# A change to a kernel

A Trainium2 kernel in raw Bass. Each change is traced through the code before it is run; then its result is given, and at the end why.

## The inputs

From the reference program:

~~~python
D_MODEL = 2048
BATCH = 1
SEQ = 256
DEPTH = 1
CHUNK = 64
Q_BLOCK = 128
N_BRANCH = 3
D_RNN = D_MODEL // 2
N_RNN_BLOCKS = 8
RNN_BLOCK = D_RNN // N_RNN_BLOCKS
CONV_WIDTH = 4
LRU_C = 8.0
N_HEADS = 8
HEAD_DIM = 128
D_ATTN = N_HEADS * HEAD_DIM
D_POOL = D_MODEL // 2
POOL_WINDOWS = (2, 4, 8, 16)
N_POOL_GROUPS = 4
POOL_GROUP = D_POOL // N_POOL_GROUPS
D_FF = ((-(-8 * D_MODEL // 3) + 255) // 256) * 256
NORM_EPS = 1e-6
IN_SIZES = (D_RNN, D_RNN, D_ATTN, D_ATTN, D_ATTN, N_HEADS, D_POOL, N_BRANCH * D_MODEL)
D_IN = D_RNN * 2 + D_ATTN * 3 + N_HEADS + D_POOL + N_BRANCH * D_MODEL
MIX_DIM = D_MODEL
RWKV_HEAD = 64
RWKV_DIM = MIX_DIM // 2
RWKV_HEADS = RWKV_DIM // RWKV_HEAD
RWKV_DECAY_LORA = max(32, int(round(1.8 * RWKV_DIM ** 0.5 / 32)) * 32)
RWKV_AAA_LORA = max(32, int(round(1.8 * RWKV_DIM ** 0.5 / 32)) * 32)
RWKV_MV_LORA = max(32, int(round(0.6 * RWKV_DIM ** 0.5 / 32)) * 32)
RWKV_GN_EPS = RWKV_HEAD * 1e-5
RWKV_L2_EPS = 1e-12
GDN_HEAD = 128
def setup_inputs(seed=0):
    out = dict(first_inputs(seed))
    for name, value in second_inputs(seed + 1).items():
        if name != "x":
            out[name + "_2"] = value
    return out
def setup_inputs(seed=0):
    import zlib
    import numpy as np
    out = dict(_drawn_inputs(seed))
    spreads = {}
    factors = {'b_rg': 37.67,
     'b_ig': 23.467,
     'rwkv_w_up_2': 8.0,
     'rwkv_a0_2': 3.591,
     'rwkv_k_k_2': 11.164,
     'rwkv_k_a_2': 2.701,
     'rwkv_r_k_2': 3.451,
     'rwkv_ln_w_2': 2.86,
     'rwkv_ln_b_2': 8.0,
     'gdn_norm_w_2': 3.067}
    for name, (base, spread) in spreads.items():
        noise = np.random.default_rng([zlib.crc32(name.encode()), seed]).standard_normal(out[name].shape)
        drawn = base * np.exp(spread * noise) if base else spread * noise
        out[name] = __import__('jax').numpy.asarray(drawn.astype(out[name].dtype))
    for name, factor in factors.items():
        out[name] = (out[name] * factor).astype(out[name].dtype)
    return out
~~~

## The kernel

This version passes the check below. Parts that the changes do not touch are left out, as marked.

~~~python
from contextlib import ExitStack
import concourse.bass as bass
from concourse import mybir
F32 = mybir.dt.float32
F32R = mybir.dt.float32r
ALU = mybir.AluOpType
ACT = mybir.ActivationFunctionType
AX_X = mybir.AxisListType.X
P = 128
T = 256
D = 2048
KT = D // P
NT = 8
# ... lines 14 to 23 left out
    def __init__(self, before, strips, bodies, sources, ends=None):
# ... lines 25 to 48 left out
def build(nc, a, out):
    ctx = ExitStack()
    with ctx:
        base = -(-nc.sbuf_base // 64) * 64
        RING, XO, HHO, HLO, HO = base, base + 48 * KB, base + 64 * KB, base + 80 * KB, base + 96 * KB
# ... lines 54 to 70 left out
        def bank(b):
            return psum[:, b, :]
# ... lines 73 to 107 left out
        ident = const("ident", [P, P])
        pair_at = const_at[0]
        ones = const("ones", [P, P])
# ... lines 111 to 180 left out
        def slot(name, off, shape=(NT, T)):
            return at(name, [P, *shape], off)
        R0, R1, R2, R3, R4, R5 = (RING + 8 * KB * n for n in range(6))
        w_upa = slot("w_up_a_up", TO + 16 * KB, (1024,))
        w_gu = slot("g_up", TO + 24 * KB, (2, 1024))
        lp = slot("lora", TO + 8 * KB, (3, T))
        lpd = slot("lora_shift", TO + 11 * KB, (3, T))
        spare = proj2[:, 40:48, :]
        Rw, Kw, Vw = proj2[:, 0:8, :], proj2[:, 8:16, :], proj2[:, 16:24, :]
        ld, reset = slot("log_decay", TO), spare
        cum, a_lr = slot("cum_decay", TO + 8 * KB), slot("a_rate", TO + 16 * KB)
        kk, rw_tmp, bonus = slot("kk", HO), slot("rw_scratch", HO + 8 * KB), slot("bonus", HHO + 8 * KB)
        gate_made = slot("rwkv_gate_made", TO + 24 * KB)
        AR = at("a_tilde_r", [P, 2, NT, T], HLO)
        at_f, Rt = AR[:, 0, :, :], AR[:, 1, :, :]
        bt_f = Rw
        gate2 = slot("rwkv_gate", R3)
        UNITS = (32, 64)
        at_tok, bt_tok = slot("a_tokens", R2, (2, 1024)), slot("b_tokens", R4, (2, 1024))
        kt_tok, v_tok2 = slot("k_tokens", HO, (2, 1024)), slot("v_tokens2", HHO, (2, 1024))
        gram = slot("rw_gram", TO, (4, *UNITS))
        nt_r, akt, rbt, rkt = (gram[:, k, :, :] for k in range(4))
        x_r = slot("rw_x", HO + 8 * KB, UNITS)
        GRAMS = [(cp, kind, g) for cp in range(2) for kind, g in (("b", 0), ("b", 1), ("x", 0), ("k", 0), ("k", 1))]
        GRAM_BANKS = (0, 2, 4, 6, 0, 2, 4, 6, 2, 6)
        xt_r, z_r = slot("rw_xt", R0, UNITS), slot("rw_z", R1, UNITS)
        z1, wt = slot("rw_z1", R5, UNITS), slot("rw_wt", WO + 8 * KB, (NT, T))
        u_tok, state = slot("rw_u", WO, (1024,)), slot("rwkv_state", WO + 4 * KB, (NT, 64))
        y_rw = Vw
        gn_sq = slot("gn_squares", R5)
        cv = proj2[:, 24:40, :]
        gn = [at(f"gdn_small{n}", [2 * H, T], HO + 8 * KB + KB * n) for n in range(8)]
        kk_rows, l2_rows = at("kk_rows", [64, T], ones_at), at("l2_rows", [64, T], ones_at)
        kk_rows_r, l2_rows_r = at("kk_rows_r", [64, T], row_sums_at, F32R), at("l2_rows_r", [64, T], row_sums_at, F32R)
        UP = slice(32, 64)
        l2s = slot("gdn_l2", TO + 16 * KB, (8, T))
        x_g, aqk = slot("gd_x", HLO, (16, P)), slot("gd_aqk_t", TO + 8 * KB, (16, P))
        nt_g, xt_g = slot("gd_nt", HO + 8 * KB, (16, P)), slot("gd_xt", TO + 16 * KB, (16, P))
        GU = (16, 64)
        x_gc, xt_gc = slot("gd_x_chunks", TO + 4 * KB, GU), slot("gd_xt_chunks", R2, GU)
        z_gc, z_low = slot("gd_z_chunks", TO, GU), slot("gd_z_lower", HLO + 8 * KB, GU)
        v_beta = slot("gd_v_beta", WO + 8 * KB, (16, P))
        k_bg, k_g = slot("gd_k_beta_g", HHO, (NT, P)), slot("gd_k_g", HHO + 4 * KB, (NT, P))
        q_g, s_g = slot("gd_q_g", TO + 24 * KB, (NT, P)), slot("gd_state", TO + 28 * KB, (NT, P))
        u_g = slot("gd_u", HLO, (16, P))
        w_g, v_new = slot("gd_w_t", HLO + 8 * KB, (NT, P)), slot("gd_v_new", HLO + 12 * KB, (NT, P))
        o_g, o_sq = slot("gd_o", HO + 8 * KB), slot("gd_o_sq", TO)
        z_sig = slot("gd_z_sig", R1)
        def hc(x):
            h = 2 * (x % 8) + x // 8
            return slice(64 * h, 64 * h + 64)
        def hr(x):
            return slice(64 * (x // 8), 64 * (x // 8) + 64)
        def bc(m, n):
            return m[:].unsqueeze(1).to_broadcast([P, n, P])
# ... lines 236 to 242 stand in the diff
                "gd_u1", "gd_u2", "gd_u3", "gd_w", "gd_s", "gd_ws", "gd_o0", "gd_o1", "gd_o2", "gd_o3", "gd_o_sum", "gd_o_bc0", "gd_o_bc1"],
            "scalar": ["lora_tok", "lora_act", "gd_beta", "gd_expA", "ld_out", "a_out", "g_out", "gd_eg_rows", "kk_sq", "gd_tok_exp",
# ... lines 245 to 251 stand in the diff
        made = {e: 0 for e in STEPS}
        def step(name):
            e, k = step_of[name]
            made[e] += 1
            assert made[e] == k, name
            return step_sem[e]
        def at_step(name):
            e, k = step_of[name]
            return step_sem[e], k
        sems = {}
        def S(name):
            if name not in sems:
                sems[name] = sem(name)
            return sems[name]
        landed = [sem(f"chunk_landed{s}") for s in range(4)]
        hi_ready, lo_ready = sem("chunk_hi_ready"), sem("chunk_lo_ready")
        chunks_used, strips_out = sem("chunks_used"), sem("strips_evacuated")
        par_landed = sem("params_landed")
        consts = sem("constants_built")
        x_piece = [sem(f"x_landed{q}") for q in range(4)]
        g_landed, g_turned, g_ready = sem("g_mix_landed"), sem("g_mix_transposed"), sem("g_mix_ready")
        par_turned, par_ready, x_ready = sem("params_transposed"), sem("params_ready"), sem("x_ready")
        n_turned, n_u, n_sq, n_hi, n_diag, n_sum, n_mean, n_root, h_ready = (
            sem(f"norm_{x}") for x in ("transposed", "gained", "squared", "hi", "rstd_diag", "rstd_rows", "mean", "root", "split"))
        first_half_used, scaled_act = sem("first_token_half_used"), sem("final_scaled_scalar")
        gain_landed, xg_ready, final_scaled = sem("gain_row_landed"), sem("x_gained"), sem("final_scaled")
        ffn_silu, ffn_up, ffn_turned, rows_read, col_ready = (
            sem(x) for x in ("ffn_silu", "ffn_up", "ffn_transposed", "rstd_rows_read", "rstd_col_ready"))
        y2_parts, y2_hi, y2_made = sem("y2_split"), sem("y2_hi"), sem("y2_made")
        merged_hi, y_hi = sem("merged_hi"), sem("y_hi")
        mw_landed, mix_tables = sem("mixer_weights_landed"), sem("mixer_tables_built")
        f_logits = sem("f_logits_summed")
        sp_abs, sp_exp = sem("softplus_abs"), sem("softplus_exp")
        pool_in, pool_mm = sem("pooled_ready"), sem("pool_product")
        conv_u, gates_mm, r_sig, i_sig = sem("conv_u"), sem("lru_gate_products"), sem("lru_r"), sem("lru_i")
        lru_a, lru_th, lru_sq, lru_var, lru_root = (sem(f"lru_{x}") for x in ("decay", "tanh", "decay_squared", "variance", "input_scale"))
        gelu_sq, gelu_arg, gelu_sig = sem("gelu_squared"), sem("gelu_argument"), sem("gelu_sigmoid")
        f_rows = sem("f_rows")
        sc_mm, sc_max, sc_exp, sc_p, sc_t, sc_pt, sc_o, sc_y = (
            sem(f"attn_{x}") for x in ("scores", "max", "exp", "probs", "transposed", "probs_t", "product", "out"))
        y_ready, merged_ready = sem("y_split"), sem("merged_split")
        merged_sum, merged_turned, ffn_hi = sem("merged_added"), sem("merged_transposed"), sem("ffn_hi")
        pool_out, lru_iu, lam_ready = sem("pool_out"), sem("lru_gated_input"), sem("lambda_ready")
        ffn_sig, ffn_split = sem("ffn_sigmoid"), sem("ffn_split")
        out_stored = sem("out_stored")
        chain = {k: sem(f"{k}_order") for k in ("vector", "scalar", "gpsimd", "tensor")}
        w_in = a["w_in"][0].rearrange("(k p) n -> p k n", p=P)
        def sl(w, k, c):
            return w[:, CK * k:CK * k + CK, bass.ds(c, CN)]
        def h_rhs(kt):
            return Hh[:, kt, :], Hl[:, kt, :]
        def mixed_rhs(n):
            return lambda kt: (Mh[:, kt, :], Ml[n][:, kt, :])
        SLOT = (5, 0, 1, 2, 3, 4)
        in1 = Gemm(None, [(4, h_rhs)] * 2, 6,
# ... lines 307 to 364 left out
        def _(sp):
# ... lines 366 to 370 left out
            sp.wait_ge(*at_step("rows_cleared"))
# ... lines 372 to 464 left out
        def _(gp):
            settle = settler(gp, "gpsimd")
            gp.memset(rows[1][:], 0.0).then_inc(step("rows_cleared"), 1)
            gp.memset(ident[:], 0.0)
            gp.memset(low_rows[:], 0.0)
            gp.memset(causal[:], 0.0)
            settle(gp.memset(ones[:], 1.0))
            gp.affine_select(out=ident[:], in_=ident[:], compare_op=ALU.not_equal, fill=1.0, base=0,
# ... lines 473 to 484 left out
                                        pattern=pattern, channel_multiplier=cm))
            settle(gp.affine_select(out=low_rows[:], in_=low_rows[:], compare_op=ALU.is_ge, fill=-1.0, base=47, pattern=[[0, 1]],
                                    channel_multiplier=-1))
            gp.affine_select(out=low_rows[0:32, :], in_=low_rows[0:32, :], compare_op=ALU.is_ge, fill=-1.0, base=15, pattern=[[0, 1]],
                             channel_multiplier=-1)
            sel_rows = sel[0:2 * H, :]
            settle(gp.memset(sel_rows, 1.0))
            keep(sel_rows, 0, [[1, 8 * P]], -64)
            gp.affine_select(out=sel_rows, in_=sel_rows, compare_op=ALU.is_ge, fill=0.0, base=63, pattern=[[-1, 8 * P]],
                             channel_multiplier=64).then_inc(mix_tables, 1)
            gp.wait_ge(ffn_split, FF // CN)
            for m in (head_ones, hsel):
                settle(gp.memset(m[:], 1.0))
            twice = lambda m: m[:].rearrange("p n (m r) -> p n m r", m=2)
            settle(gp.affine_select(out=twice(hsel), in_=twice(hsel), compare_op=ALU.is_ge, fill=0.0, base=0,
                                    pattern=[[P, NT], [0, 2], [-64, 2 * H]], channel_multiplier=1))
            settle(gp.affine_select(out=twice(hsel), in_=twice(hsel), compare_op=ALU.is_ge, fill=0.0, base=63,
                                    pattern=[[-P, NT], [0, 2], [64, 2 * H]], channel_multiplier=-1))
            keep(head_ones, 0, [[-CH, P // CH], [0, CH]], 1)
            keep(head_ones, CH - 1, [[CH, P // CH], [0, CH]], -1)
            def chunk_mask(m, first):
                n64 = [[0, CH]]
                for n in range(6):
                    s = 2 ** n
                    keep(m[:, n, :], -s - first, [[-s, CH // s], [0, s]], 1)
                    keep(m[:, n, :], 2 * s - 1 + first, [[2 * s, CH // (2 * s)], [0, 2 * s]], -1)
                keep(m[:, 6, :], -1 + first, [[1, CH]], -1)
                keep(m[:, 6, :], -first, [[-2, CH // 2], [0, 2]], 1)
                keep(m[:, 7, :], -1 + first, [[1, CH]], -1)
                keep(m[:, 8, :], first, [[1, CH]], -1)
                keep(m[:, 9, :], first, [[1, CH]], -1)
                keep(m[:, 9, :], -first, [[-1, CH]], 1)
                for n in range(10):
                    if first:
                        keep(m[:, n, :], -first, n64, 1)
                    else:
                        keep(m[:, n, :], CH - 1, n64, -1)
            settle(gp.memset(chunk_masks[:], 1.0))
            chunk_mask(chunk_masks, 0)
            gp.wait_ge(chunks_used, dn1.end)
            settle(gp.memset(chunk_masks_upper[:], 1.0))
            chunk_mask(chunk_masks_upper, CH)
            gp.tensor_tensor(chunk_masks[:], chunk_masks[:], chunk_masks_upper[:], ALU.add).then_inc(step("masks_built"), 1)
            gp.wait_ge(rows_read, 2)
            settle(gp.memset(hsel_pair[:], 1.0))
            settle(gp.affine_select(out=twice(hsel_pair), in_=twice(hsel_pair), compare_op=ALU.is_ge, fill=0.0, base=0,
                                    pattern=[[-2, NT], [0, 2], [1, 2 * H]], channel_multiplier=0))
            gp.affine_select(out=twice(hsel_pair), in_=twice(hsel_pair), compare_op=ALU.is_ge, fill=0.0, base=1,
                             pattern=[[2, NT], [0, 2], [-1, 2 * H]], channel_multiplier=0).then_inc(step("pair_built"), 1)
            gp.wait_ge(*at_step("r_shifted"))
            settle(gp.memset(reset, 1.0))
            gp.memset(reset.rearrange("p k (c t) -> p (k c) t", t=CH)[:, :, 0:1], 0.0).then_inc(step("reset_built"), 1)
            gp.wait_ge(*at_step("rk_sum"))
            centre = head_ones
            settle(gp.tensor_scalar(centre[:], centre[:], -1.0 / 64, None, ALU.mult))
# ... lines 540 to 545 stand in the diff
                last = gp.tensor_copy(x[:], bcc(chunk_eye, 32))
            last.then_inc(step("eyes_made"), 1)
            gp.wait_ge(S("rw_gram"), 20)
            gp.memset(state[:], 0.0).then_inc(S("rw_state"), 1)
            for half in range(2):
                hs = slice(4 * half, 4 * half + 4)
                for o, g, base, cm in ((0, x_g, -1, 1), (1, aqk, 0, -1)):
                    v = g[:].rearrange("p (c h) n -> p c h n", c=2)[:, :, hs, :]
                    gp.wait_ge(S("gd_gam"), 2 * half + o + 1)
                    gp.affine_select(out=v, in_=v, compare_op=ALU.is_ge, fill=0.0, base=base, pattern=[[0, 2], [0, 4], [-cm, P]],
                                     channel_multiplier=cm).then_inc(S("gd_gam_masked"), 1)
            gp.wait_ge(S("gd_gam_masked"), 4)
            gp.wait_ge(S("rw_y_mm"), 4)
            gp.memset(xt_g[64:P, :, 0:64], 0.0).then_inc(S("gd_xt_cleared"), 1)
            gp.wait_ge(S("gd_xt_cleared"), 1)
            for half in range(2):
                n = slice(4 * half, 4 * half + 4)
                gp.wait_ge(S("gn_m"), half + 1)
                if half:
                    gp.wait_ge(S("gn_b"), 1)
                gp.tensor_tensor(y_rw[:, n, :], y_rw[:, n, :], bonus[:, n, :], ALU.add).then_inc(S("gn_b"), 1)
        @block.tensor
        def _(pe):
            mm, tr = nc.tensor.matmul, nc.tensor.transpose
            def turn_x(q, s, x):
                for k in range(4):
                    for t in range(2):
                        last = tr(pair(s)[:, k, t * P:(t + 1) * P], x[:, t, (4 * q + k) * P:(4 * q + k + 1) * P], ident[:])
                last.then_inc(n_turned, 1)
            pe.wait_ge(consts, 2)
            pe.wait_ge(g_landed, 16)
            tr(bank(0)[:, 0:KT], g_rows[:], ident[0:KT, 0:KT]).then_inc(g_turned, 1)
            def first_turn(q):
                pe.wait_ge(x_piece[q], 16)
                wait(pe, n_u, q - 1)
                turn_x(q, 2 + q % 2, X)
            def turn_params():
                pe.wait_ge(n_u, 4)
                pe.wait_ge(par_landed, 16 * (sum(len(g) for g in groups) + 10))
# ... lines 585 to 592 stand in the diff
                    last = mm(bank(7)[:, t * P:(t + 1) * P], ones[:], rstd_diag[:, t, :], start=(t == 0), stop=True,
                              skip_group_check=True)
                last.then_inc(n_sum, 1)
            def product(g, i, j, acc, rhs, start, stop):
                pe.wait_ge(lo_ready, g.chunk(i, j) + 1)
                wh, wl = hi[j % g.hi], lo[j % g.ring]
                for f in range(4):
                    for k in range(CK):
                        xh, xl = rhs(k)
                        c = slice(f * P, (f + 1) * P)
                        mm(acc[:, f, :], wh[:, k, c], xh, start=(start and k == 0 and f % 2 == 0),
                           stop=False, skip_group_check=True)
                        mm(acc[:, f, :], wl[:, k, c], xh, start=False, stop=False, skip_group_check=True)
                        last = mm(acc[:, f, :], wh[:, k, c], xl, start=False,
                                  stop=(stop and k == CK - 1), skip_group_check=True)
                last.then_inc(chunks_used, 1)
            def product_tokens(g, i, j, acc, lhs, start, stop):
                pe.wait_ge(lo_ready, g.chunk(i, j) + 1)
                wh, wl = hi[j % g.hi], lo[j % g.ring]
                for t in range(2):
                    for k in range(CK):
                        xh, xl = lhs(k)
                        c = slice(t * P, (t + 1) * P)
                        mm(acc[:, t, :], xh[:, c], wh[:, k, :], start=(start and k == 0), stop=False, skip_group_check=True)
                        mm(acc[:, t, :], xh[:, c], wl[:, k, :], start=False, stop=False, skip_group_check=True)
                        last = mm(acc[:, t, :], xl[:, c], wh[:, k, :], start=False, stop=(stop and k == CK - 1),
                                  skip_group_check=True)
                last.then_inc(chunks_used, 1)
            def body(g, i, parts=None, n_norm=0, last_turn=None):
                j = 0
                for s, (n, rhs) in enumerate(g.strips):
                    wait(pe, strips_out, g.strip(i, s) - 1)
                    for c in range(n):
                        if parts is not None and s == 0:
                            pe.wait_ge(parts, 4 * n_norm + c + 1)
                        product(g, i, j, pair(s % 2), lambda k: rhs(CK * c + k), c == 0, c == n - 1)
                        if parts is not None and s == 0 and last_turn and c in last_turn:
                            last_turn[c]()
                        if parts is not None and s == 0 and c == n - 1:
                            rstd_rows(n_norm // 2)
                        j += 1
            def turn_merged(n):
                pe.wait_ge(merged_sum, 2 * n + 2)
                wait(pe, merged_ready, n - 1)
                for k in range(4):
                    for t in range(2):
                        last = tr(pair(2 + n % 2)[:, k, t * P:(t + 1) * P], gated[:, t, k * P:(k + 1) * P], ident[:])
                last.then_inc(merged_turned, 1)
            def merge_body(i):
                j = 0
                for s, (n, rhs) in enumerate(mer.strips):
                    pe.wait_ge(strips_out, mer.strip(i, s) - 1)
                    if i == 0 and s in (1, 5):
                        pe.wait_ge(y_ready, 2 if s == 1 else 3)
                    for c in range(n):
# ... lines 648 to 653 left out
            def turn_ffn(n_parts):
                pe.wait_ge(ffn_up, n_parts)
                for k in range(4):
                    for t in range(2):
                        last = tr(pair(2)[:, k, t * P:(t + 1) * P], act_up[:, t, k * P:(k + 1) * P], ident[:])
# ... lines 659 to 805 left out
            q, kk = proj[:, 2 * NT:3 * NT, :], proj[:, 3 * NT:4 * NT, :]
            def scores(h):
# ... lines 808 to 814 left out
                for t in range(2):
                    n, o = (t + 1) * P, t * P
                    dst = s[:, t * P:t * P + n]
                    mm(dst, q[:, h, o:o + P], kk[:, h, 0:n], start=(t == 0), stop=False, skip_group_check=True)
# ... lines 819 to 821 left out
            def turn(h):
                pe.wait_ge(sc_p, h + 1)
                wait(pe, sc_pt, h)
                for b in range(3):
                    last = tr(bank(6)[:, b * P:(b + 1) * P], probs[:, h % 2, b * P:(b + 1) * P], ident[:])
# ... lines 827 to 859 left out
            def lora_turn():
                pe.wait_ge(*at_step("lora_tok"))
                for t in range(2):
                    for o, c0, c1 in ((bank(6)[:, 0:T], 0, P), (bank(6)[:, T:2 * T], P, 2 * P), (bank(7)[0:32, 0:T], 2 * P, 288),
                                      (bank(7)[0:2 * H, T:2 * T], 288, 304), (bank(4)[0:2 * H, 0:T], 304, 320)):
                        last = tr(o[:, t * P:(t + 1) * P], lora_tok[:, t, c0:c1], ident[:])
# ... lines 866 to 898 left out
            def token_scalars():
# ... lines 900 to 902 left out
                once = ident[0:2 * H, 0:2 * H].rearrange("p (h r) -> p h r", r=2)[:, :, 0]
# ... lines 904 to 909 left out
            def in2_body(i):
                j = 0
                for s in range(2):
                    wait(pe, strips_out, in2.strip(i, s) - 1)
                    for c in range(4):
# ... lines 915 to 933 left out
                        if i == 3 and j == 0:
                            pe.wait_ge(*at_step("masks_built"))
# ... lines 936 to 945 left out
                        if i == 5 and j == 4:
                            pe.wait_ge(*at_step("rw_bonus"))
                            pe.wait_ge(*at_step("gd_sq"))
                            pe.wait_ge(*at_step("pair_built"))
# ... lines 950 to 953 left out
            pe.wait_ge(*at_step("l2_rows"))
            over_heads(4, l2_rows_r[UP, :]).then_inc(step("l2_bc"), 1)
            pe.wait_ge(strips_out, in2.sbase + in2.ns * in2.bodies)
            pe.wait_ge(*at_step("kw_made"))
            for cp in range(2):
                tk = slice(cp * P, (cp + 1) * P)
                for m, src in enumerate((ld, bt_f, Kw, Vw)):
                    if cp:
                        pe.wait_ge(S("rw_kv_tok_out" if m >= 2 else "rw_ab_tok_out"), m % 2 + 1)
                    elif m == 2:
                        pe.wait_ge(*at_step("gd_qk"))
                    if m == 3 and not cp:
                        pe.wait_ge(*at_step("centre_made"))
                    for n in range(NT):
                        o = bank(2 * m + n // 4)[:, (n % 4) * P:(n % 4 + 1) * P]
                        if m < 3:
                            last = tr(o, src[:, n, tk], ident[:])
# ... lines 971 to 973 left out
            pe.wait_ge(*at_step("rw_fm"))
# ... lines 975 to 1081 left out
            for g in range(4):
# ... lines 1083 to 1092 left out
                if g >= 2:
                    if g == 3:
                        pe.wait_ge(S("gd_nt_out"), 2)
                    for b in range(2):
                        for u in range(4):
                            last = tr(bank(6 + b)[:, u * P:(u + 1) * P], x_g[:, 8 * (g - 2) + 4 * b + u, :], ident[:])
                        last.then_inc(step(f"gd_nt{2 * (g - 2) + b}"), 1)
                wait(pe, S("rw_y_out"), 2 * (g - 1))
                for x in by_turns:
                    n = x % 8
                    last = mm(bank(c)[hr(x), n * 64:(n + 1) * 64], state[hr(x), n, :], Rt[hr(x), n, tc], start=(n == 0), stop=False,
# ... lines 1104 to 1135 left out
            def turn_v(m):
# ... lines 1137 to 1139 left out
                for u in range(4):
                    last = tr(bank(3 - m % 2)[:, u * P:(u + 1) * P], cv[:, 8 + 4 * (m % 2) + u, (m // 2) * P:(m // 2 + 1) * P], ident[:])
                last.then_inc(step(f"gd_v_t{m}"), 1)
            def turn_k(c):
                pe.wait_ge(S("gd_v_beta"), 3 + c)
                for u in range(4):
                    last = tr(bank(3 - c)[:, u * P:(u + 1) * P], cv[:, 4 + u, c * P:(c + 1) * P], ident[:])
# ... lines 1147 to 1260 left out
        def _(act):
# ... lines 1262 to 1276 left out
            def chunks(g, i, j0, j1):
                for j in range(j0, j1):
                    act.wait_ge(landed[j % g.ring], g.landed(i, j))
                    wait(act, chunks_used, g.chunk(i, j) - g.hi + 1)
                    A(hi[j % g.hi][:], raw[j % g.ring][:], ACT.Copy).then_inc(hi_ready, 1)
# ... lines 1282 to 1483 left out
            act.wait_ge(*at_step("lora_mm"))
            act.wait_ge(rows_read, 2)
            for t in range(2):
                A(lora_tok[:, t, 0:288], bank(4 + t)[:, 0:288], ACT.Copy, scale=rcol[:, t:t + 1])
                last = A(lora_tok[:, t, 288:320].rearrange("p (m r) -> p m r", r=2),
                         bank(4 + t)[:, 288:LC].unsqueeze(2).to_broadcast([P, 2 * H, 2]), ACT.Copy, scale=rcol[:, t:t + 1])
            last.then_inc(step("lora_tok"), 1)
            chunks(in2, 1, 4, 7)
            act.wait_ge(*at_step("lora_in"))
            A(lp[0:64, 0, :], lp[0:64, 0, :], ACT.Tanh)
            A(lp[:, 1, :], lp[:, 1, :], ACT.Sigmoid)
            A(lp[0:32, 2, :], lp[0:32, 2, :], ACT.Sigmoid).then_inc(step("lora_act"), 1)
            A(gb[:], gb[:], ACT.Sigmoid).then_inc(step("gd_beta"), 1)
            chunks(in2, 1, 7, 8)
            sp_e(2, gn[1][:])
            A(alog[:], alog[:], ACT.Exp).then_inc(step("gd_expA"), 1)
            def rate(dst, bias, got, done):
                act.wait_ge(*at_step(got))
                for n in range(NT):
                    last = A(dst[:, n, :], bank(4 + n // 2)[:, (n % 2) * T:(n % 2 + 1) * T], ACT.Sigmoid, bias=pcol(bias, n))
                last.then_inc(step(done), 1)
            chunks(in2, 2, 0, 2)
            rate(ld, "rwkv_w0_2", "zw_mm", "ld_out")
            chunks(in2, 2, 2, 4)
            rate(a_lr, "rwkv_a0_2", "za_mm", "a_out")
            chunks(in2, 2, 4, 6)
            act.wait_ge(*at_step("g_mm"))
            for b in range(4):
                last = A(gate_made[:, 2 * b:2 * b + 2, :].rearrange("p k n -> p (k n)"), bank(4 + b), ACT.Copy)
            last.then_inc(step("g_out"), 1)
            chunks(in2, 2, 6, 8)
            act.wait_ge(*at_step("gd_tok"))
            A(gb[:], row_sums[:], ACT.Exp).then_inc(step("gd_eg_rows"), 1)
            act.wait_ge(*at_step("kk"))
            A(rw_tmp[:], kk[:], ACT.Square).then_inc(step("kk_sq"), 1)
            chunks(in2, 3, 0, 1)
            act.wait_ge(*at_step("gd_tok_out"))
            A(tokp[:, 4:6, :], tokp[:, 0:2, :], ACT.Exp)
            A(tokp[:, 6, :], tokp[:, 6, :], ACT.Exp).then_inc(step("gd_tok_exp"), 1)
            act.wait_ge(*at_step("l_prev"))
            A(ld[:], ld[:], ACT.Exp).then_inc(step("e_prev"), 1)
            chunks(in2, 3, 1, 4)
            act.wait_ge(*at_step("kk_mean"))
            A(kk_rows[UP, :], kk_rows[UP, :], ACT.Sqrt).then_inc(step("kk_root"), 1)
            chunks(in2, 3, 4, 8)
            chunks(in2, 4, 0, 4)
            act.wait_ge(*at_step("at_made"))
            A(kk[:], cum[:], ACT.Exp).then_inc(step("e_plus"), 1)
            chunks(in2, 4, 4, 5)
            A(cum[:], cum[:], ACT.Exp, scale=-1.0).then_inc(step("e_minus"), 1)
            chunks(in2, 4, 5, 8)
            act.wait_ge(*at_step("gd_cv_qk"))
            A(cv[:, 0:8, :], spare, ACT.Sigmoid).then_inc(step("gd_sig_qk"), 1)
            chunks(in2, 5, 0, 4)
            act.wait_ge(*at_step("bt_made"))
            A(l2s[:], cv[:, 0:8, :], ACT.Square).then_inc(step("gd_sq"), 1)
# ... lines 1540 to 1548 stand in the diff
            for cp in range(2):
                for m, dst in enumerate((at_tok, bt_tok)):
                    act.wait_ge(S("rw_tok"), 4 * cp + m + 1)
                    A(dst[:, cp, :], psum[:, 2 * m:2 * m + 2, :].rearrange("p b n -> p (b n)"), ACT.Copy).then_inc(S("rw_ab_tok_out"), 1)
            act.wait_ge(S("rw_tok"), 8)
            A(v_tok2[:, 1, :], psum[:, 6:8, :].rearrange("p b n -> p (b n)"), ACT.Copy).then_inc(S("rw_ab_tok_out"), 1)
            for cp in range(2):
                act.wait_ge(S("rw_z1"), cp + 1)
                A(z1[:, 16 * cp:16 * cp + 16, :].rearrange("p u n -> p (u n)"), psum[:, 2:4, :].rearrange("p b n -> p (b n)"),
                  ACT.Copy).then_inc(S("rw_z1_out"), 1)
            for half in range(2):
                act.wait_ge(*at_step(f"gd_g_rows{half}"))
                hs = slice(4 * half, 4 * half + 4)
                for o, g in ((0, x_g), (1, aqk)):
                    for c in range(2):
                        for h in range(4 * half, 4 * half + 4):
                            rows_h = bank(2 + h % 4 // 2)[:, (h % 2) * T + c * P:(h % 2) * T + (c + 1) * P]
                            col_h = tokp[:, c, h:h + 1] if o else tokp[:, 8 + c, h:h + 1]
                            last = A(g[:, 8 * c + h, :], rows_h, ACT.Relu, bias=col_h, scale=-1.0 if o else 1.0)
                    last.then_inc(S("gd_fall"), 1)
                for o, g in ((0, x_g), (1, aqk)):
                    act.wait_ge(S("gd_fall"), 2 * half + o + 1)
                    v = g[:].rearrange("p (c h) n -> p c h n", c=2)[:, :, hs, :]
                    A(v, v, ACT.Exp, scale=-1.0).then_inc(S("gd_gam"), 1)
            act.wait_ge(S("inv_z_out"), 20)
            act.wait_ge(S("inv_x"), 20)
            for cp in range(2):
                act.wait_ge(S("rw_wt"), cp + 1)
                for g in (2 * cp, 2 * cp + 1):
                    last = A(wt[:, :, g * CH:(g + 1) * CH], bank(g).rearrange("p (n t) -> p n t", n=NT), ACT.Copy)
                last.then_inc(S("rw_wt_out"), 1)
            for g in range(4):
                cp, c = g // 2, g % 2
                tp = slice(64 * c, 64 * c + 64)
                act.wait_ge(S("rw_u_mm"), g + 1)
                A(u_tok[tp, 512:1024], bank(7 - 2 * cp)[tp, :], ACT.Copy).then_inc(S("rw_u_act"), 1)
                if g == 0:
                    A(z_sig[:], proj2[:, 40:48, :], ACT.Sigmoid).then_inc(S("gd_z_sig"), 1)
                if g >= 2:
                    for b in range(2):
                        act.wait_ge(*at_step(f"gd_nt{2 * (g - 2) + b}"))
                        u = 8 * (g - 2) + 4 * b
                        A(nt_g[:, u:u + 4, :].rearrange("p k n -> p (k n)"), bank(6 + b), ACT.Copy).then_inc(S("gd_nt_out"), 1)
                act.wait_ge(S("rw_y_mm"), g + 1)
                for f, y in ((ACT.Copy, y_rw), (ACT.Square, gn_sq)):
                    A(y[:, :, g * CH:(g + 1) * CH], bank(c).rearrange("p (k n) -> p k n", k=NT), f).then_inc(S("rw_y_out"), 1)
            def chunk_hi(n):
                chunks(wo2, 0, n, n + 1)
            def scaled_v(m):
                act.wait_ge(*at_step(f"gd_v_t{m}"))
                for u in range(4):
                    h, c = 4 * (m % 2) + u, m // 2
                    last = A(v_beta[:, 8 * c + h, :], bank(3 - m % 2)[:, u * P:(u + 1) * P], ACT.Copy, scale=tokp[:, 2 + c, h:h + 1])
                last.then_inc(S("gd_v_beta"), 1)
            def scaled_k(c):
                act.wait_ge(*at_step(f"gd_k_t{c}"))
# ... lines 1605 to 1608 left out
            act.wait_ge(*at_step("rw_fm"))
# ... lines 1610 to 1657 left out
        def _(dve):
# ... lines 1659 to 1687 left out
            def root_diagonals():
                for t in range(2):
                    last = V.tensor_scalar(rstd_diag[:, t, :], ident[:], rcol[:, t:t + 1], None, ALU.mult)
# ... lines 1691 to 1695 left out
            def chunks(g, i, j0, j1):
                for j in range(j0, j1):
                    dve.wait_ge(hi_ready, g.chunk(i, j) + 1)
                    r = j % g.ring
                    V.tensor_tensor(lo[r][:], raw[r][:], hi[j % g.hi][:].bitcast(F32), ALU.subtract).then_inc(lo_ready, 1)
# ... lines 1701 to 1742 left out
            def inverse_rows(rows, r):
                settle(V.reciprocal(rows[UP, :], rows[UP, :]))
                return split_rows(rows, r, UP)
# ... lines 1746 to 1876 left out
            V.tensor_copy(ident_r[:], ident[:])
# ... lines 1878 to 2126 left out
            for n in range(NT):
                last = V.tensor_scalar(kk[:, n, :], Kw[:, n, :], pcol("rwkv_k_k_2", n), None, ALU.mult)
            last.then_inc(step("kk"), 1)
# ... lines 2130 to 2154 left out
            dve.wait_ge(*at_step("reset_built"))
# ... lines 2156 to 2179 left out
            chunks(in2, 3, 4, 5)
            f(3, 0)
            dve.wait_ge(*at_step("kk_root"))
            inverse_rows(kk_rows, kk_rows_r).then_inc(step("kk_rows"), 1)
            chunks(in2, 3, 5, 6)
            settle(V.scalar_tensor_tensor(Kw, rw_tmp[:], 1.0, Kw, ALU.add, ALU.mult))
            chunks(in2, 3, 6, 7)
            for n in range(NT):
                last = V.scalar_tensor_tensor(rw_tmp[:, n, :], Rw[:, n, :], pcol("rwkv_r_k_2", n), Kw[:, n, :], ALU.mult, ALU.mult)
            last.then_inc(step("rk"), 1)
            chunks(in2, 3, 7, 8)
            dve.wait_ge(*at_step("kk_bc"))
            V.tensor_tensor(v4(kk[:]), psum[:, 4:8, :], v4(kk[:]), ALU.mult).then_inc(step("kk_out"), 1)
            chunks(in2, 4, 0, 1)
            f(3, 1)
            dve.wait_ge(*at_step("kk_out"))
            settle(V.tensor_tensor(a_lr[:], kk[:], a_lr[:], ALU.mult))
            chunks(in2, 4, 1, 2)
            dve.wait_ge(*at_step("e_prev"))
            V.scalar_tensor_tensor(ld[:], kk[:], -1.0, ld[:], ALU.mult, ALU.mult).then_inc(step("at_made"), 1)
            chunks(in2, 4, 2, 3)
            dve.wait_ge(*at_step("rk_sum"))
            V.tensor_tensor(v4(rw_tmp[:]), psum[:, 4:8, :], v4(Vw), ALU.mult).then_inc(step("rw_bonus"), 1)
            chunks(in2, 4, 3, 4)
            dve.wait_ge(strips_out, in2.strip(3, 1) + 1)
            settle(conv(0, 0))
            chunks(in2, 4, 4, 5)
            f(4, 0)
            settle(conv(0, 1))
            chunks(in2, 4, 5, 6)
            settle(conv(0, 2))
            chunks(in2, 4, 6, 7)
            conv(0, 3).then_inc(step("gd_cv_qk"), 1)
            chunks(in2, 4, 7, 8)
            dve.wait_ge(*at_step("e_plus"))
            settle(V.tensor_copy(chunk_decay[:], kk[:].rearrange("p k (c t) -> p k c t", t=CH)[:, :, :, CH - 1]))
            V.tensor_tensor(kk[:], Rw, kk[:], ALU.mult).then_inc(step("rt_made"), 1)
            chunks(in2, 5, 0, 1)
            f(4, 1)
            dve.wait_ge(*at_step("gd_sig_qk"))
            V.tensor_tensor(cv[:, 0:8, :], cv[:, 0:8, :], spare, ALU.mult).then_inc(step("gd_silu_qk"), 1)
            chunks(in2, 5, 1, 2)
            dve.wait_ge(*at_step("e_minus"))
            dve.wait_ge(*at_step("rt_made"))
            V.tensor_tensor(bt_f, a_lr[:], cum[:], ALU.mult).then_inc(step("bt_made"), 1)
            chunks(in2, 5, 2, 3)
            dve.wait_ge(*at_step("gd_silu_qk"))
            dve.wait_ge(strips_out, in2.strip(4, 1) + 1)
            settle(conv(1, 0))
            chunks(in2, 5, 3, 4)
            settle(conv(1, 1))
            chunks(in2, 5, 4, 5)
            settle(conv(1, 2))
            chunks(in2, 5, 5, 6)
            conv(1, 3).then_inc(step("gd_cv_v"), 1)
# ... lines 2235 to 2250 stand in the diff
            dve.wait_ge(*at_step("gate_kept"))
            for cp in range(2):
                for m, dst in ((2, kt_tok), (3, v_tok2))[0:2 - cp]:
                    dve.wait_ge(S("rw_tok"), 4 * cp + m + 1)
                    V.tensor_copy(dst[:, cp, :], psum[:, 2 * m:2 * m + 2, :].rearrange("p b n -> p (b n)")).then_inc(S("rw_kv_tok_out"), 1)
            def under(x, mask, src, n):
                V_mask = mask.bitcast(mybir.dt.int32).unsqueeze(1).to_broadcast([P, n, CH // 2])
                return V.copy_predicated(x, V_mask, src)
            def gram_masks(i):
                cp, kind, g = GRAMS[i]
                dve.wait_ge(S("rw_gram"), 2 * i + 2)
                for half in range(2):
                    b = bank(GRAM_BANKS[i] + half)
                    if kind == "x":
                        u = slice(16 * cp + 8 * half, 16 * cp + 8 * half + 8)
                        under(x_r[:, u, 0::2], low_c[0][:, 0::2], b.rearrange("p (u n) -> p u n", u=8)[:, :, 0::2],
                              8).then_inc(S("rw_gram_out"), 1)
                        continue
                    u = slice(16 * cp + 8 * half + 4 * g, 16 * cp + 8 * half + 4 * g + 4)
                    both = b.rearrange("p (u m t) -> p u m t", u=4, m=2)
                    k = 0 if kind == "b" else 1
                    last = V.tensor_tensor(gram[:, k::2, u, :].rearrange("p m u t -> p u m t"), both,
                                           chunk_masks[:, 7:9, :].unsqueeze(1).to_broadcast([P, 4, 2, CH]), ALU.mult)
                    if kind == "b":
                        last = under(xt_r[:, u, 1::2], low0_t_c[:, 1::2], both[:, :, 0, 1::2], 4)
                    last.then_inc(S("rw_gram_out"), 1)
                if kind == "x":
                    dve.wait_ge(S("rw_gram_out"), 2 * i + 2)
                    for half in range(2):
                        dve.sem_inc(S("inv_x_out"), 1)
            def inverse_z(k, b):
                u = slice(8 * b, 8 * b + 8)
                dve.wait_ge(S("inv_z"), 4 * k + b + 1)
                V.tensor_tensor(z_r[:, u, :], bank(b % 2).rearrange("p (u n) -> p u n", u=8), bcc(low_c[k + 1], 8),
                                ALU.mult).then_inc(S("inv_z_out"), 1)
            def inverse_x(k, b):
                u = slice(8 * b, 8 * b + 8)
                dve.wait_ge(S("inv_x"), 4 * k + b + 1)
                m = (x_r if k < 4 else xt_r)[:, u, :]
                V.tensor_tensor(m, m, bank(4 + b).rearrange("p (u n) -> p u n", u=8), ALU.add).then_inc(S("inv_x_out"), 1)
            def inverse_turn(k, b):
                u = slice(8 * b, 8 * b + 8)
                dve.wait_ge(S("inv_x_out"), 4 * k + 4 + b + 1)
                V.transpose(xt_r[:, u, :], x_r[:, u, :]).then_inc(S("inv_xt_out"), 1)
            def gd_lower(c, h0, h1):
                if c == 0 and h0 == 0:
                    dve.wait_ge(*at_step("gd_gram"))
                    dve.wait_ge(S("gd_gam_masked"), 3)
                    dve.wait_ge(*at_step("gd_scalars"))
                for h in range(h0, h1):
                    last = V.scalar_tensor_tensor(x_g[:, 8 * c + h, :], bank(2 + c)[:, (h // 2) * P:(h // 2 + 1) * P],
                                                  tokp[:, 10 + c, h:h + 1], x_g[:, 8 * c + h, :], ALU.mult, ALU.mult)
                if h1 == H:
                    last.then_inc(S("gd_n"), 1)
            dve.wait_ge(*at_step("eyes_made"))
            for i in range(7):
                gram_masks(i)
            for k in range(5):
                inverse_z(k, 0)
# ... lines 2310 to 2394 left out
            for k in range(5):
# ... lines 2396 to 2403 left out
                elif k == 2:
                    dve.wait_ge(S("gn_root"), 1)
                    inverse_rows(head_rstd, head_rstd_r).then_inc(S("gn_rows"), 1)
# ... lines 2407 to 2450 left out
            inverse_rows(head_rstd, head_rstd_r).then_inc(S("gd_o_rows"), 1)
# ... lines 2452 to 2505 left out
~~~

## The check

Each version is built for the chip and then run in the instruction-level simulator with its race detector on. The run must end, and the outputs must be finite and agree with the reference within bounds. A version can fail by a data race, a semaphore race, a deadlock, NaN or inf, wrong values, a read of memory that it has not written, or a refusal by the build. The simulator fills memory that was never written with NaN and refuses most reads of bytes that still belong to an earlier tile.

## Change 1, to the kernel above

~~~diff
--- before.py
+++ after.py
@@ -236,7 +236,7 @@
         def bcc(m, n):
             return m.unsqueeze(1).to_broadcast([P, n, 64])
         STEPS = {
-            "gpsimd": ["rows_cleared", "masks_built", "pair_built", "reset_built", "centre_made", "eyes_made"],
+            "gpsimd": ["rows_cleared", "masks_built", "pair_built", "reset_built", "centre_made", "rw_fm", "eyes_made"],
             "tensor": ["lora_mm", "lora_turned", "zw_mm", "za_mm", "g_mm", "gd_tok", "kk_sum", "kk_bc", "rk_sum", "gd_l2", "l2_bc",
                 "gd_g_rows0", "gd_g_rows1", "gd_gram", "gd_nt0", "gd_nt1", "gd_nt2", "gd_nt3", "gd_qk_gram", "gn_var", "gd_v_t0", "gd_eg", "gd_v_t1", "gd_v_t2",
                 "gd_v_t3", "gd_k_t0", "gn_bc0", "gd_k_t1", "gn_bc1", "gd_z_low0", "gd_z_low1", "gd_x_low0", "gd_x_low1", "gd_u0",
@@ -245,7 +245,7 @@
                 "e_prev", "kk_root", "e_plus", "e_minus", "gd_sig_qk", "gd_sq", "gd_l2_root", "gd_sig_v", "gate_kept", "at_kept"],
             "vector": ["wf_spread", "f_raw", "rnn_out", "rows_rounded", "x_rescaled", "lora_lo", "ab_out", "lora_out", "lora_in", "kk", "r_shifted", "gd_cum",
                 "gd_tok_out", "l_prev", "gd_scalars", "kk_mean", "kk_rows", "rk", "kk_out", "at_made", "rw_bonus", "gd_cv_qk", "rt_made",
-                "gd_silu_qk", "bt_made", "gd_cv_v", "gd_l2_mean", "l2_rows", "kw_made", "gd_silu_v", "rw_fm", "gd_qk"],
+                "gd_silu_qk", "bt_made", "gd_cv_v", "gd_l2_mean", "kw_made", "gd_silu_v", "l2_rows", "gd_qk"],
         }
         step_sem = {e: sem(f"{e}_steps") for e in STEPS}
         step_of = {n: (e, k + 1) for e in STEPS for k, n in enumerate(STEPS[e])}
@@ -540,6 +540,8 @@
             gp.tensor_tensor(centre[:], centre[:], ident[:], ALU.add).then_inc(step("centre_made"), 1)
             gp.wait_ge(*at_step("rw_bonus"))
             gp.wait_ge(chunks_used, in2.end)
+            gp.wait_ge(*at_step("rt_made"))
+            gp.tensor_copy(Rt, kk[:]).then_inc(step("rw_fm"), 1)
             c0 = col["rwkv_ln_b_2"]
             settle(gp.tensor_tensor(bonus[:], rw_tmp[:], par1[:, c0:c0 + NT].unsqueeze(2).to_broadcast([P, NT, T]), ALU.add))
             for x in (x_r, xt_r):
@@ -585,8 +587,14 @@
                 for (c, k), tile in zip(spans, rows):
                     last = tr(bank(6)[:, c:c + k], tile[0:k, :], ident[0:k, 0:k])
                 last.then_inc(par_turned, 1)
+            def keep_clock(n):
+                for k in range(n):
+                    mm(bank(2)[:, 0:P], ident[:], ones[:], start=True, stop=True, skip_group_check=True)
+            keep_clock(5)
             first_turn(0)
+            keep_clock(5)
             first_turn(1)
+            keep_clock(5)
             def rstd_rows(n):
                 pe.wait_ge(n_diag, n + 1)
                 for t in range(2):
@@ -1540,9 +1548,9 @@
             chunks(in2, 5, 4, 7)
             act.wait_ge(*at_step("gd_l2_mean"))
             A(l2_rows[UP, :], l2_rows[UP, :], ACT.Sqrt).then_inc(step("gd_l2_root"), 1)
-            chunks(in2, 5, 7, 8)
             act.wait_ge(*at_step("gd_cv_v"))
             A(cv[:, 8:16, :], spare, ACT.Sigmoid).then_inc(step("gd_sig_v"), 1)
+            chunks(in2, 5, 7, 8)
             act.wait_ge(chunks_used, in2.end)
             A(gate2[:], gate_made[:], ACT.Copy).then_inc(step("gate_kept"), 1)
             A(at_f, ld[:], ACT.Copy).then_inc(step("at_kept"), 1)
@@ -2235,16 +2243,15 @@
             chunks(in2, 5, 6, 7)
             dve.wait_ge(*at_step("gd_l2"))
             V.tensor_scalar(l2_rows[UP, :], bank(4)[UP, 0:T], 1e-6, None, ALU.add).then_inc(step("gd_l2_mean"), 1)
-            chunks(in2, 5, 7, 8)
-            dve.wait_ge(*at_step("gd_l2_root"))
-            inverse_rows(l2_rows, l2_rows_r).then_inc(step("l2_rows"), 1)
             V.tensor_tensor(Kw, Kw, cum[:], ALU.mult).then_inc(step("kw_made"), 1)
             dve.wait_ge(*at_step("gd_sig_v"))
             V.tensor_tensor(cv[:, 8:16, :], cv[:, 8:16, :], spare, ALU.mult).then_inc(step("gd_silu_v"), 1)
             dve.wait_ge(*at_step("gd_silu_v"))
             f(5, 0)
+            chunks(in2, 5, 7, 8)
+            dve.wait_ge(*at_step("gd_l2_root"))
+            inverse_rows(l2_rows, l2_rows_r).then_inc(step("l2_rows"), 1)
             f(5, 1)
-            V.tensor_copy(Rt, kk[:]).then_inc(step("rw_fm"), 1)
             dve.wait_ge(*at_step("l2_bc"))
             V.scalar_tensor_tensor(v4(cv[:, 0:4, :]), v4(cv[:, 0:4, :]), float(P) ** -0.5, psum[:, 4:6, :], ALU.mult, ALU.mult)
             V.tensor_tensor(v4(cv[:, 4:8, :]), v4(cv[:, 4:8, :]), psum[:, 6:8, :], ALU.mult).then_inc(step("gd_qk"), 1)
~~~

### Trace

**Step 1. Inventory, in diff order.**
- `STEPS["gpsimd"]` gains `rw_fm` between `centre_made` and `eyes_made`. `rw_fm` leaves the vector list, and `l2_rows` moves behind `gd_silu_v`.
- GpSimd gains a wait on `rt_made` and `gp.tensor_copy(Rt, kk[:])`, which reads kk at HO and writes Rt in the second half of AR at HLO.
- TensorE gains `keep_clock(5)` three times: matmuls of `ident` and `ones` into bank 2.
- ScalarE moves `chunks(in2, 5, 7, 8)` behind `gd_sig_v`.
- VectorE moves chunk 7, the wait on `gd_l2_root` and `inverse_rows(l2_rows, ...)` behind `f(5, 0)`, and loses its Rt copy.

**Step 2. Do the step counters still agree with issue order?** GpSimd issues rows_cleared 1, masks_built 2, pair_built 3, reset_built 4, centre_made 5, rw_fm 6, eyes_made 7, which matches its list. VectorE now issues gd_cv_v, gd_l2_mean, kw_made, gd_silu_v, l2_rows, gd_qk, which is the new list. ScalarE keeps gd_l2_root, gd_sig_v, gate_kept, at_kept. The `assert made[e] == k` holds on these lines.

**Step 3. `keep_clock`.** The calls follow `pe.wait_ge(consts, 2)`, the same wait that admits `ident` to the first transpose. The lines that increment `consts` are left out, so readiness of `ones` is not fully shown. Its memset is issued before the affine_select on `ident`, and it is settled. `first_turn(0)` writes `pair(2)` and `first_turn(1)` writes `pair(3)`. By the use of `psum[:, 4:8, :]` beside pairs, these are banks 4 to 7, so bank 2 is separate. Each matmul has `start=True` and writes 128 fp32 columns, 512 bytes of a 2 KiB bank. The operands are both fp32 with 128 partitions. The later first product opens its bank with `start` as well. These writes never reach a printed reader.

**Step 4. Can moving chunk 7 stall anything?** Traced at body 5:
- ScalarE makes hi for j = 4, 5, 6, waits `gd_l2_mean`, takes the root, waits `gd_cv_v`, makes `gd_sig_v`, then makes hi for j = 7.
- VectorE makes lo for j = 6, waits `gd_l2`, posts `gd_l2_mean` and `kw_made`, waits `gd_sig_v`, multiplies, evacuates strip 0, then waits for hi 7.
- `gd_sig_v` needs only `gd_l2_mean` and `gd_cv_v`, both posted earlier by VectorE.
- `f(5, 0)` needs products j = 0 to 3, whose lo parts were made earlier.
- TensorE's last product, j = 7, needs lo 7, which follows `f(5, 0)`. `f(5, 1)` comes after that.
- `l2_bc` on TensorE waits `l2_rows`, which VectorE posts before `f(5, 1)` and before its own wait on `l2_bc`.

The `gd_l2` product stands in lines 950 to 953 or near them, left out. The printed waits at `i == 5 and j == 4` do not name anything moved behind chunk 7. No cycle appears.

**Step 5. Does the reorder expose `spare`?** `f(5, 0)` overwrites part of proj2 40:48, which is `spare`. The ScalarE read is `gd_sig_v`, which is waited for, and the VectorE read is `gd_silu_v`, also waited for by `dve.wait_ge(*at_step("gd_silu_v"))` ahead of `f(5, 0)`. Closed. `l2_rows` sits at `ones_at`, and nothing printed writes it between the root and the reciprocal. `l2_rows_r` is read by TensorE after `l2_rows`.

**Step 6. The new copy: what must have happened before it?** kk is last written by `V.tensor_tensor(kk[:], Rw, kk[:], ALU.mult).then_inc(step("rt_made"), 1)`, and GpSimd waits `rt_made`. Rt overlays Hl, whose last readers are the in2 products; GpSimd waits `chunks_used` at `in2.end`. Both operands are SBUF, which GpSimd can reach. The readers of Rt stand behind `pe.wait_ge(*at_step("rw_fm"))`, now GpSimd count 6. The producer side is sound.

**Step 7. Who overwrites kk after the copy reads it?** The declarations give `kk ... = slot("kk", HO)` with shape (8, 256), 8 KiB at HO, and `kt_tok ... = slot("k_tokens", HO, (2, 1024))`, the same 8 KiB. So kt_tok is kk's memory. The writer is VectorE: `V.tensor_copy(dst[:, cp, :], ...)` with cp = 0, m = 2, touching HO to HO + 4 KiB, which is kk tiles 0 to 3.

Before the change, the reader was on VectorE's own queue ahead of that writer. Now the reader is on GpSimd. The question is whether any wait carries GpSimd count 6 to VectorE.

**Step 8. The waits in front of the kt_tok write.** After `f(5, 1)`, VectorE waits:
- `l2_bc`, from TensorE, which rests on `l2_rows`;
- `gate_kept`, from ScalarE, which rests on `chunks_used` at `in2.end`;
- `rw_tok` at 4*0 + 2 + 1 = 3.

TensorE posts the third `rw_tok` after the m = 2 transposes. For m = 0, 1, 2 at cp = 0 it has waited `l2_rows`, `strips_out`, `kw_made` and `gd_qk`. Those come from VectorE, apart from any strips evacuated elsewhere. Its only GpSimd wait there is `centre_made`, count 5, at m = 3. That comes after the third post, and it would still not cover count 6.

TensorE's `rw_fm` wait stands after both cp trips. VectorE's next GpSimd wait is `eyes_made`, after the token copies. Lines 971 to 973 are left out, but they sit inside the branch for m = 3 and the increment, and the printed `rw_fm` wait follows them.

Could the reader's own wait order it? `chunks_used` at `in2.end` releases GpSimd and starts VectorE's `f(5, 1)` path too. It is a common ancestor and orders neither against the other. The Trainium skill's architecture page states that engines run in parallel and synchronise only through semaphores. Its SBUF page says the VectorE and GpSimd port lock goes to whichever instruction issues first, so the lock gives no order either.

**Step 9. The second trip.** cp = 1, m = 2 writes HO + 4 KiB to HO + 8 KiB, kk tiles 4 to 7, after `rw_tok` 7. TensorE's waits on this path are `rw_ab_tok_out` and `rw_kv_tok_out`, from ScalarE and VectorE, plus `centre_made`. GpSimd's copy remains unordered with this write as well.

**Step 10. Remaining places.** `x_r` and `xt_r` are filled by GpSimd after the copy, on its own queue. ScalarE's later wait on `rw_fm` now names GpSimd; the lines after it are left out. TensorE's gram products still see Kw and bt_f through `kw_made`. Nothing there precedes the finding.

**Step 11. Weighing.** The counters, the chunk 7 reorder and the bank 2 matmuls hold on the printed lines. The fault is the write-after-read on HO: `gp.tensor_copy(Rt, kk[:])` against VectorE's copy into `kt_tok`, with no semaphore path between them. It exists on every schedule for a detector that follows ordering, whether or not the bytes happen to survive. Wrong values would only be a possible consequence. The forecast is a data race.

Verdict before the run: it fails with a data race (chance of passing: 5 in 100).

### Result

The version failed with a data race.

~~~text
RaceCondition: Single-core race (core 0)
WRITE(k_tokens_171) without proper synchronization with prior op READ(kk_163) which is Pool instruction #120, but this WRITE is only synchronized with Pool instructions through #117.
Prior Instruction I-1161 :  PL TensorCopy wait:S[vector_steps]>=23 out=[dt.float32@a_tilde_r_167_set+2048:[[4096, 128], [1, 2048]]] in=[dt.float32@kk_163_set:[[2048, 128], [1, 2048]]]  update:S[gpsimd_steps]++1
Current Instruction I-17085 : DVE TensorCopy wait:S[rw_tok]>=3 out=[dt.float32@k_tokens_171_set:[[2048, 128], [1, 1024]]] in=[dt.float32@psum_set+2048:[[4096, 128], [1, 1024]]]  update:S[rw_kv_tok_out]++1
~~~

## Trying a fix

Step 7 found this fault, and steps 8 and 9 found no wait closing it. `kk_163` is read by Pool #120, while the `k_tokens_171` write knows Pool only through #117. VectorE needs the `rw_fm` count, 6, before its first `kt_tok` write; one wait ahead of the loop covers both trips.

~~~diff
--- before.py
+++ after.py
@@ -2257,4 +2257,5 @@
             V.tensor_tensor(v4(cv[:, 4:8, :]), v4(cv[:, 4:8, :]), psum[:, 6:8, :], ALU.mult).then_inc(step("gd_qk"), 1)
             dve.wait_ge(*at_step("gate_kept"))
+            dve.wait_ge(*at_step("rw_fm"))
             for cp in range(2):
                 for m, dst in ((2, kt_tok), (3, v_tok2))[0:2 - cp]:
~~~

The wait orders both `kt_tok` writes after GpSimd's read of `kk`. It should not deadlock: `rw_bonus` and `rt_made` are posted earlier by VectorE, and `in2.end` needs only chunk 7, also already made. No count changes, since `eyes_made` stays 7. What remains is a second fault hidden by the first, most likely in left-out lines around the clock matmuls, or in ones that relied on `rw_fm` carrying VectorE's progress. The printed lines show neither. Chance of passing: 87 in 100.

The patched version passed the check.

The run confirms that the new wait removes the reported race and that nothing else fails in the check; it was not run on a chip. It proves no other hunk alone. The patch cures the fault, and `kt_tok` can no longer be filled during GpSimd's `Rt` copy. "`in2.end` needs only chunk 7" is false: the count covers all in2 products, and chunk 7 is the last. The forecast's hidden fault was a guess at left-out lines.

## Why change 1 failed

Overlapping accesses on two engines, at least one of them a write, need a semaphore path from the earlier to the later. The Trainium skill's architecture page says engines synchronise only through semaphores, and the message applies this to a read followed by a write. Before the change the read of `kk` stood on VectorE ahead of `gd_qk`, which TensorE waited for before it posted the third `rw_tok`, so VectorE's wait on `rw_tok` covered that read. On a chip the values could be wrong: if VectorE's write ran first, `Rt` would take token data.

The trace in hindsight. The forecast was right. Step 7 decided it by finding `kt_tok` in kk's memory, and step 8 by showing that no wait carries GpSimd count 6 to VectorE. The failing run does not settle step 9's second write, cp = 1 at `rw_tok` 7, which the same repair line covers. Step 3's readiness of `ones`, step 4's place of the `gd_l2` product, step 5's claim that `f(5, 0)` writes `spare`, step 6's overlay of Hl and step 8's reading of the omitted lines 971 to 973 rested on left-out lines. The patched version keeps those edits and passed, which shows no fault there but does not prove each reading.

To carry over. When a copy moves to another engine, list the later writers of its source bytes under every name at that offset, and check that a wait on the new engine's completion reaches each one.
